# A change to a kernel

A Trainium2 kernel in raw Bass. Each change is traced through the code before it is run; then its result is given, and at the end why.

## The inputs

From the reference program:

~~~python
D_MODEL = 1024
BATCH = 1
SEQ = 512
DEPTH = 1
HEAD_DIM = 64
NORM_EPS = 1e-6
RWKV_HEADS = 8
RWKV_WIDTH = RWKV_HEADS * HEAD_DIM
LORA_DECAY = 64
LORA_AAA = 64
LORA_GATE = 128
RWKV_COLS = 3 * RWKV_WIDTH + LORA_DECAY + LORA_AAA + LORA_GATE
RWKV_SPLITS = (RWKV_WIDTH, 2 * RWKV_WIDTH, 3 * RWKV_WIDTH,
               3 * RWKV_WIDTH + LORA_DECAY, 3 * RWKV_WIDTH + LORA_DECAY + LORA_AAA)
RWKV_GN_EPS = 64e-5
CONV_WIDTH = 512
CONV_K = 3
CONV_COLS = 3 * CONV_WIDTH
ATTN_GROUPS = ((128, 1), (512, 4), (2048, 16))
HEADS_PER_GROUP = 4
ATTN_HEADS = HEADS_PER_GROUP * len(ATTN_GROUPS)
ATTN_WIDTH = ATTN_HEADS * HEAD_DIM
ATTN_COLS = 3 * ATTN_WIDTH
ATTN_OUT_WIDTH = HEADS_PER_GROUP * HEAD_DIM
ALIBI_MAX_EXP = 8.0
N_BRANCH = 3
GATE_COLS = N_BRANCH * D_MODEL
IN_COLS = RWKV_COLS + CONV_COLS + ATTN_COLS + GATE_COLS
IN_SPLITS = (RWKV_COLS, RWKV_COLS + CONV_COLS, RWKV_COLS + CONV_COLS + ATTN_COLS)
D_FF = ((8 * D_MODEL + 767) // 768) * 256
~~~

The reference program's inputs, by name, type and shape:

~~~text
x: float32 [1, 512, 1024]
norm_mix_pre: float32 [1, 1024]
norm_mix_post: float32 [1, 1024]
norm_ffn_pre: float32 [1, 1024]
norm_ffn_post: float32 [1, 1024]
w_in: float32 [1, 1024, 8704]
rwkv_mu: float32 [1, 1792]
rwkv_w0: float32 [1, 512]
rwkv_w_up: float32 [1, 64, 512]
rwkv_a0: float32 [1, 512]
rwkv_a_up: float32 [1, 64, 512]
rwkv_g_up: float32 [1, 128, 512]
rwkv_k_k: float32 [1, 512]
rwkv_k_a: float32 [1, 512]
rwkv_r_k: float32 [1, 8, 64]
rwkv_ln_w: float32 [1, 512]
rwkv_ln_b: float32 [1, 512]
conv_w: float32 [1, 3, 512]
w_branch: float32 [1, 1280, 1024]
w_out: float32 [1, 1024, 1024]
w_ffn_in: float32 [1, 1024, 5632]
w_ffn_out: float32 [1, 2816, 1024]
~~~

## The kernel

This version passes the check below. Parts that the changes do not touch are left out, as marked.

~~~python
import math
from contextlib import ExitStack
import concourse.bass as bass
from concourse import mybir
def hybrid_layer(nc, x, norm_mix_post, norm_ffn_pre, norm_ffn_post, w_in, rwkv_w_up, rwkv_a_up, rwkv_g_up,
                 rwkv_ln_w, rwkv_ln_b, w_branch, w_out, w_ffn_in, w_ffn_out, x_t, channel_params, out, spill):
    F = mybir.dt.float32
    R = mybir.dt.float32r
    I32 = mybir.dt.int32
    ALU = mybir.AluOpType
    ACT = mybir.ActivationFunctionType
    AX = mybir.AxisListType.X
    P = 128
    SEQ, D = x.shape[1], x.shape[2]
    NT = SEQ // P
    KT = D // P
    HD = 64
    RW = rwkv_ln_w.shape[1]
    NH = RW // HD
    NJ = RW // P
    CW = 512
    CJ = CW // P
    HG, NG, NK = 4, 3, 2
# ... lines 24 to 27 left out
    FT = w_ffn_out.shape[1] // P
# ... lines 29 to 32 left out
    CONV_T = 0
# ... lines 34 to 40 left out
    PITCH = SEQ + PAD
    LEVELS = 6
    SC = 256
    SLOT = KT * SC
    N_RWKV = RT * P // SC
    N_WIN = w_in.shape[2] // SC
    PER_T = 6
    LO_PARTS = 4
    S_REST = N_RWKV + NT * PER_T
    N_LEFT = N_WIN - S_REST
    N_MERGE, N_OUT, N_FIN, N_FOUT = D // SC, KT // 2, FT, FT // 2
    S_ATT = N_WIN + 1
# ... lines 53 to 59 stand in the diff
    C_A0 = C_W0 + NJ
    C_KK = C_A0 + NJ
    C_KA = C_KK + NJ
    C_RK = C_KA + NJ
    C_CONV = C_RK + NJ
    C_PRE = C_CONV + 3 * CJ
# ... lines 66 to 69 left out
    PIECES = [(0, 1), (1, 2), (2, 3), (3, 4), (4, 6), (6, KT)]
# ... lines 71 to 73 left out
    with ExitStack() as ctx:
        top = [(nc.sbuf_base + 127) // 128 * 128]
        def size(shape):
            return (4 * math.prod(shape[1:]) + 31) // 32 * 32
        def fixed(name, shape, dt=F):
            t = nc.alloc_sbuf_tensor_at(name, shape, dt, offset=top[0])
            top[0] += size(shape)
            return t
# ... lines 82 to 87 stand in the diff
        causal_chunk = fixed("causal_chunk", [P, 4, HD])
        AT_RUN = top[0]
        chunk_run = fixed("chunk_run", [P, SEQ])
        head_rows = nc.alloc_sbuf_tensor_at("head_rows", [P, 2 * P], F, offset=top[0])
# ... lines 92 to 94 left out
        AT_LORA = top[0]
# ... lines 96 to 102 left out
        def arena(name, shape, offset, dt=F):
            assert ARENA + offset + size(shape) <= nc.sbuf_usable_end, (name, offset)
            return nc.alloc_sbuf_tensor_at(name, shape, dt, offset=ARENA + offset), offset + size(shape)
# ... lines 106 to 110 left out
        AT_Q = up32(ATT_T * PITCH * 4)
        y_c, AT_TAIL = arena("y_c", [P, 2, SEQ], AT_YC)
        causal, _ = arena("causal", [P, 2, P], AT_Q)
        wide_mask, _ = arena("wide_mask", [P, LEVELS, HD], AT_Q + 4 * 2 * P)
# ... lines 115 to 124 left out
        bias_win, _ = arena("bias_win", [P, HG, 2 * P], AT_YC)
# ... lines 126 to 134 left out
        skip_f, _ = arena("skip_f", [P, P], AT_ROWS + 4 * 2 * NJ * P)
        weights, _ = arena("weights", [P, NK, SEQ], AT_TAIL)
# ... lines 137 to 142 left out
        yb_lo, _ = arena("yb_lo", [P, CJ, PITCH], CONV_T * PITCH4, R)
# ... lines 144 to 157 left out
        wt, _ = arena("wt", [P, NH, HD], o)
        cum, o = arena("cum", [P, NJ, P], e)
        tt, _ = arena("tt", [P, NH, HD], e)
# ... lines 161 to 163 left out
        qb, _ = arena("qb", [P, NH, HD // 2], o)
        sq, o = arena("sq", [P, NJ, P], e)
        xs, _ = arena("xs", [P, NH, HD], e)
# ... lines 167 to 177 left out
        y_a, _ = arena("y_a", [P, NJ, SEQ], (o + 512 + 511) // 512 * 512)
# ... lines 179 to 186 left out
        assert o <= (AT_TAIL + 4 * (5 * NH * HD + NJ * P + 2 * RW) + 512 + 511) // 512 * 512
        x_in, o = arena("x_in", [P, NT, D], AT_C)
        gain_mix, o = arena("gain_mix", [P, D], o)
        x_gained, o = arena("x_gained", [P, NT, D], o)
# ... lines 191 to 205 stand in the diff
        class Signal:
            def __init__(self, name, per=1):
                self.sem, self.per = ctx.enter_context(nc.semaphore(name)), per
            def at(self, turn=0, k=0):
                return turn * self.per + k + 1
        def sem(name):
            return ctx.enter_context(nc.semaphore(name))
        raw_loaded = [sem("raw_loaded_even"), sem("raw_loaded_odd")]
        hi_ready, lo_ready, slot_used = sem("hi_ready"), sem("lo_ready"), sem("slot_used")
        piece_loaded = [sem(f"piece_loaded_{i}") for i in range(len(PIECES))]
        second_loaded = [sem(f"second_loaded_{i}") for i in range(len(PIECES) - 1)] + [raw_loaded[1]]
# ... lines 217 to 223 left out
        win_loaded, dil_loaded, conv_loaded = sem("win_loaded"), sem("dil_loaded"), sem("conv_loaded")
# ... lines 225 to 230 left out
        gain_ffn_loaded = sem("gain_ffn_loaded")
# ... lines 232 to 237 left out
        turned, h_hi_ready, h_lo_ready = sem("turned"), sem("h_hi_ready"), sem("h_lo_ready")
# ... lines 239 to 246 left out
        xm_ready, lora_ready, gate_ready = Signal("xm_ready"), Signal("lora_ready"), Signal("gate_ready")
        z_done, g_done = Signal("z_done"), Signal("g_done")
        z_ready, sig_ready, sums_run, exps_ready = Signal("z_ready"), Signal("sig_ready"), Signal("sums_run"), Signal("exps_ready")
        kk_ready, sq_ready, ssq_done, ssq_ready = Signal("kk_ready"), Signal("sq_ready"), Signal("ssq_done"), Signal("ssq_ready")
        norm_ready, ops_ready, g_ready, rk_ready = Signal("norm_ready"), Signal("ops_ready"), Signal("g_ready"), Signal("rk_ready")
        toks_done, toks_ready, bonus_done = Signal("toks_done"), Signal("toks_ready"), Signal("bonus_done")
        mt_done, mt_ready = Signal("mt_done", NH // 2), Signal("mt_ready", NH // 2)
        pairs_ready, halves_ready = Signal("pairs_ready"), Signal("halves_ready")
        excess_done, excess_turned = Signal("excess_done", LEVELS - 1), Signal("excess_turned", LEVELS - 2)
        cross_done, cross_ready = Signal("cross_done"), Signal("cross_ready")
        w_done, w_ready = Signal("w_done"), Signal("w_ready")
        x_done, x_ready = Signal("x_done", 2), Signal("x_ready", 2)
        u_done, u_ready = Signal("u_done", 2), Signal("u_ready", 2)
        s_done, s_ready = Signal("s_done", 2), Signal("s_ready", 2)
        y_done = Signal("y_done", 2)
        y_mid, y_sq, y_var = Signal("y_mid"), Signal("y_sq"), Signal("y_var")
        y_std, y_ready, y_turned, y_a_ready = Signal("y_std"), Signal("y_ready"), Signal("y_turned"), Signal("y_a_ready")
# ... lines 264 to 266 left out
        att_merged, pair_merged, merged_ready = sem("att_merged"), sem("pair_merged"), sem("merged_ready")
        branch_read = sem("branch_read")
        z_tile_done, z_root, x1_ready = sem("z_tile_done"), sem("z_root"), sem("x1_ready")
# ... lines 270 to 275 stand in the diff
            return proj[:, j0:j0 + n, lo:lo + width]
        def head_of(gi, hh, which):
            rows, j = slice(HD * (hh % 2), HD * (hh % 2) + HD), hh // 2
# ... lines 279 to 285 left out
        def lo_of(n, q=LO_PARTS - 1):
            return n * LO_PARTS + (q + 1)
# ... lines 288 to 296 left out
        at = lambda h, c: c if h < NH // 2 else 1 - c
# ... lines 298 to 328 left out
        assert SUMS == QUARTER
        top_of = lambda kind, t=slice(0, NT): small[:, 0:NK * NT * HG].rearrange("p (g t h) -> p g t h", g=NK, t=NT)[:, kind, t]
# ... lines 331 to 336 stand in the diff
        def turn_bank(t, half):
            return (0, 2, 0, 0)[t] + half
        def turned_half(t, half):
            return ps[:, turn_bank(t, half)].rearrange("p (k c) -> p k c", c=P)
        class Chain:
            def __init__(self, eng, s):
                self.eng, self.sem, self.base, self.k, self.per, self.turn = eng, s, 0, 0, 0, 0
            def link(self, ins):
                self.k += 1
                ins.then_inc(self.sem, 1)
                self.eng.wait_ge(self.sem, self.turn * self.per + self.base + self.k)
            def loop(self, per):
                self.base, self.k, self.per = self.base + self.k, 0, per
            def begin(self, turn):
                self.turn, self.k = turn, 0
            def end(self, turns):
                assert self.k == self.per, (self.k, self.per)
                self.base, self.k, self.per, self.turn = self.base + self.per * turns, 0, 0, 0
        @block.sync
        def _(sp):
# ... lines 357 to 361 left out
            def load(n, parts):
                b = par(n)
                if not (isinstance(n, int) and n < 2):
                    sp.wait_ge(lo_ready, lo_of(n - 2))
                for dst, src in parts:
                    sp.dma_start(dst, src).then_inc(raw_loaded[b], 16)
# ... lines 368 to 418 left out
            sp.wait_ge(pv_done, N_PAIRS)
            sp.wait_ge(spilled[1 - last], SPILLED[1 - last])
            sp.wait_ge(spilled[last], SPILLED[last] - 16)
            sp.dma_start(g_att[:, 0:KT // 2], gate[2][:, 0:KT // 2]).then_inc(g_att_loaded[0], 16)
            sp.wait_ge(spilled[last], SPILLED[last])
            sp.dma_start(g_att[:, KT // 2:KT], gate[2][:, KT // 2:KT]).then_inc(g_att_loaded[1], 16)
            load_merge(1)
            sp.wait_ge(y_lo_ready, BT)
            load_gates(0)
            load_gates(1)
            for g in range(2, N_MERGE):
                load_merge(g)
                sp.wait_ge(pair_merged, g - 1)
                load_gates(g)
            for m in range(N_OUT):
                par.b = (S_OUT + m) % 2
                load(S_OUT + m, [(half2(par.b), wo[m])])
                if m == 0:
                    sp.wait_ge(slot_used, S_ATT + 1)
                    sp.dma_start(x_in[:], x[0].rearrange("(t p) d -> p t d", p=P)).then_inc(xin_loaded, 16)
                    sp.dma_start(gain_mix[:], norm_mix_post.broadcast_to((P, D))).then_inc(gains_loaded, 16)
                if m == 1:
# ... lines 441 to 456 stand in the diff
            value = 16 * (n // 2 + n % 2 + extra)
            if i is None:
                return value
            return i * (stride // 2 * (32 if n >= S_FIN else 16)) + value
        @block.gpsimd
        def _(pool):
            g = nc.gpsimd
            ch = Chain(pool, pool_chain)
            link = ch.link
            def low(n, b):
                pool.wait_ge(hi_ready, n + 1)
                for q in range(LO_PARTS):
                    c = slice(q * SLOT // LO_PARTS, (q + 1) * SLOT // LO_PARTS)
                    g.tensor_tensor(w_lo[:, b, c], w_raw[:, b, c], w_hi[:, b, c].bitcast(F), ALU.subtract).then_inc(lo_ready, 1)
            for i, (k0, k1) in enumerate(PIECES):
# ... lines 472 to 476 left out
                g.tensor_tensor(w_lo[:, 0, c], w_raw[:, 0, c], w_hi[:, 0, c].bitcast(F),
                                ALU.subtract).then_inc(piece_lo_ready if k1 < KT else lo_ready, 1 if k1 < KT else LO_PARTS)
# ... lines 479 to 530 left out
            g.iota(step_i[:], [[-1, P]], base=0, channel_multiplier=1).then_inc(dist_ready, 1)
            pool.wait_ge(y_a_ready.sem, NT)
            link(g.memset(head_rows[:], 1.0))
            for kind in range(NK):
                rows = head_rows[QUARTER * kind:QUARTER * (kind + 1)]
                link(g.affine_select(out=rows, in_=rows, compare_op=ALU.is_ge, fill=0.0, base=0,
                                     pattern=[[1, 2 * P]], channel_multiplier=-HD))
                last = g.affine_select(out=rows, in_=rows, compare_op=ALU.is_ge, fill=0.0, base=HD - 1,
                                       pattern=[[-1, 2 * P]], channel_multiplier=HD)
                if kind < NK - 1:
# ... lines 541 to 547 stand in the diff
        def _(act):
            s = nc.scalar
            ch = Chain(act, act_chain)
            link = ch.link
            def high(n, loaded, b):
                act.wait_ge(raw_loaded[b], loaded)
                if not (isinstance(n, int) and n < 2):
                    act.wait_ge(slot_used, n - 1)
                s.copy(w_hi[:, b], w_raw[:, b]).then_inc(hi_ready, 1)
            def root_mean_square(src, junk, c, root, squared, n, done):
                s.activation(junk, src, ACT.Square, accum_out=stat[:, c:c + 1]).then_inc(squared, 1)
                act.wait_ge(squared, n)
                s.activation(stat[:, root:root + 1], stat[:, c:c + 1], ACT.Sqrt, bias=stat[:, S_EPS:S_EPS + 1],
                             scale=1.0 / D).then_inc(done, 1)
            def z_root_of(t, turn, slots):
                if t < NT - 1:
                    act.wait_ge(z_tile_done, turn * (NT - 1) + t + 1)
                else:
                    act.wait_ge(slot_used, slots)
# ... lines 567 to 570 left out
            def high_turned(t):
                for half in range(2):
                    act.wait_ge(turned, 2 * t + half + 1)
                    s.copy(a_hi[:, 4 * half:4 * half + 4, t * P:(t + 1) * P], turned_half(t, half)).then_inc(h_hi_ready, 1)
# ... lines 575 to 784 left out
            for t in range(2 * NJ, BT):
                act.wait_ge(y_c_ready, t - 2 * NJ + 1)
                s.copy(y_hi(t), y_part(t)).then_inc(y_hi_ready, 1)
# ... lines 788 to 792 left out
            for g in range(N_MERGE):
# ... lines 794 to 797 left out
                s.copy(a_hi[:, 2 * g:2 * g + 2], merged[:, 2 * g:2 * g + 2]).then_inc(merged_ready, 1)
# ... lines 799 to 805 left out
            high(S_FIN, raw_value(S_FIN), S_FIN % 2)
            high_turned(1)
            z_root_of(2, 0, S_FIN)
            z_root_of(3, 0, S_FIN)
            high_turned(2)
            high(S_FIN + 1, raw_value(S_FIN + 1), (S_FIN + 1) % 2)
# ... lines 812 to 834 stand in the diff
            for t in range(NT + 1):
                if t < NT:
                    z_root_of(t, 1, N_SLOTS)
                if t > 0:
                    act.wait_ge(row_ready, t)
                    act.dma_start(out[0].rearrange("(t p) d -> t p d", p=P)[t - 1], x1[:, t - 1]).then_inc(out_stored, 16)
        @block.vector
        def _(dve):
            v = nc.vector
            ch = Chain(dve, dve_chain)
            link = ch.link
            def add_normed(t, xin, gain, dst, done):
# ... lines 847 to 850 left out
                v.tensor_tensor(dst[:, t], xin[:, t], row[:], ALU.add).then_inc(done, 1)
# ... lines 852 to 856 left out
            for k in range(KT):
                dve.wait_ge(b_hi_ready, k + 1)
                v.scalar_tensor_tensor(out=b_lo[:, k], in0=x_ct[:, k], scalar=pre[k], in1=b_hi[:, k].bitcast(F),
                                       op0=ALU.mult, op1=ALU.subtract).then_inc(b_lo_ready, 1)
# ... lines 861 to 1265 left out
            def x1_of(t):
                link(v.reciprocal(z_rstd(t), sigma(t)))
                v.scalar_tensor_tensor(out=x1[:, t], in0=x1[:, t], scalar=z_rstd(t), in1=x_in[:, t],
                                       op0=ALU.mult, op1=ALU.add).then_inc(x1_ready, 1)
# ... lines 1270 to 1289 left out
            for t in range(NT):
                dve.wait_ge(x1_root, t + 1)
                link(v.tensor_tensor(x_root(t), x_root(t), sigma(t), ALU.mult))
                link(v.reciprocal(x_root(t), x_root(t)))
# ... lines 1294 to 1325 stand in the diff
            for t in range(NT):
                add_normed(t, x1, gain_ffn, x1, row_ready)
        @block.tensor
        def _(pe):
            t_ = nc.tensor
            def three(dst, w0, w1, a0, a1, first, last):
                t_.matmul(dst, w0, a0, start=first, stop=False)
                t_.matmul(dst, w0, a1, start=False, stop=False)
                return t_.matmul(dst, w1, a0, start=False, stop=last)
            def part_ready(n, q):
                pe.wait_ge(lo_ready, lo_of(n, q))
            def by_channel(n, b, bank, ahi, alo, col_tiles=(0, 1)):
                wh = w_hi[:, b].rearrange("p (k c) -> p k c", k=KT)
                wl = w_lo[:, b].rearrange("p (k c) -> p k c", k=KT)
                for m in col_tiles:
                    c = slice(m * P, (m + 1) * P)
                    for k in range(KT):
                        if m == 0 and k % 2 == 0:
                            part_ready(n, k // 2)
                        last = three(ps[:, bank + m], wh[:, k, c], wl[:, k, c], ahi[:, k], alo[:, k], k == 0, k == KT - 1)
                return last
            def by_token(n, b, ahi, alo, first, final, t, ks=(0, 1), ready=False):
                wh = w_hi[:, b].rearrange("p (k c) -> p k c", k=2)
                wl = w_lo[:, b].rearrange("p (k c) -> p k c", k=2)
                s_ = slice(t * P, (t + 1) * P)
                for k in ks:
                    for half in range(2):
                        if not ready:
                            part_ready(n, 2 * k + half)
                        c = slice(half * SEQ, (half + 1) * SEQ)
                        last = three(ps[:, 2 * t + half], ahi(k)[:, s_], alo(k)[:, s_], wh[:, k, c], wl[:, k, c],
                                     first and k == 0, final and k == 1)
                return last
# ... lines 1359 to 1747 left out
            pe.wait_ge(h_lo_ready, 4)
# ... lines 1749 to 1754 left out
            pe.wait_ge(h_lo_ready, 2 * NT)
            first_ffn(late, 0, range(KT))
            first_ffn(late, 1, range(KT)).then_inc(slot_used, 1)
            n, par = S_FIN + 1, (S_FIN + 1) % 2
            by_channel(n, par, 2 * par, a_hi, a_lo, (0,))
            pe.wait_ge(diag_ready, NT)
            for t in range(NT):
# ... lines 1762 to 1784 stand in the diff
_INS = ["x", "norm_mix_post", "norm_ffn_pre", "norm_ffn_post", "w_in", "rwkv_w_up", "rwkv_a_up", "rwkv_g_up", "rwkv_ln_w", "rwkv_ln_b",
        "w_branch", "w_out", "w_ffn_in", "w_ffn_out", "x_t", "channel_params"]
_PARAMS = ["rwkv_mu", "rwkv_w0", "rwkv_a0", "rwkv_k_k", "rwkv_k_a", "rwkv_r_k", "conv_w", "norm_mix_pre", "norm_ffn_pre"]
def kernel(**inputs):
# ... lines 1789 to 1796 left out
    for name in _INS:
        a = _np.ascontiguousarray(laid[name])
        arrays[name] = a
        args.append(nc.dram_tensor(name, a.shape, mybir.dt.from_np(a.dtype), kind="ExternalInput").ap())
    shape = inputs["x"].shape
    args.append(nc.dram_tensor("out", shape, mybir.dt.float32, kind="ExternalOutput").ap())
    args.append(nc.dram_tensor("spill", ((inputs["w_in"].shape[2] - inputs["rwkv_mu"].shape[1]) // 128, 128, shape[1]), mybir.dt.float32, kind="Internal").ap())
# ... lines 1804 to 1806 left out
~~~

## The check

Each version is built for the chip and then run in the instruction-level simulator with its race detector on. The run must end, and the outputs must be finite and agree with the reference within bounds. A version can fail by a data race, a semaphore race, a deadlock, NaN or inf, wrong values, a read of memory that it has not written, or a refusal by the build. The simulator fills memory that was never written with NaN and refuses most reads of bytes that still belong to an earlier tile.

## Change 1, to the kernel above

~~~diff
--- before.py
+++ after.py
@@ -53,7 +53,9 @@
     S_MERGE = [N_WIN] + [S_ATT + g for g in range(1, N_MERGE)]
     S_OUT = N_WIN + N_MERGE + 1
     S_FIN = S_OUT + N_OUT
-    S_FOUT = S_FIN + N_FIN
+    N_PLAIN = 4
+    N_MIX = N_FIN - N_PLAIN
+    S_FOUT = S_FIN + N_PLAIN
     N_SLOTS = S_FOUT + N_FOUT
     C_MU = 0
     C_W0 = C_MU + RT
@@ -82,6 +84,7 @@
         w_raw = fixed("w_raw", [P, 2, SLOT])
         w_hi = fixed("w_hi", [P, 2, SLOT], R)
         w_lo = fixed("w_lo", [P, 2, SLOT], R)
+        AT_A = top[0]
         a_hi = fixed("a_hi", [P, KT, SEQ], R)
         a_lo = fixed("a_lo", [P, KT, SEQ], R)
         ident = fixed("ident", [P, P])
@@ -191,15 +194,42 @@
         gain_pre, o = arena("gain_pre", [P, D], o)
         gain_both, o = arena("gain_both", [P, D], o)
         f_all, o = arena("f_all", [P, FT, SEQ], 0)
-        f_hi, o = arena("f_hi", [P, 2, 2, SEQ], o, R)
-        f_lo, o = arena("f_lo", [P, 2, 2, SEQ], o, R)
-        x1, o = arena("x1", [P, NT, D], 2 * 4 * FT * SEQ)
-        gain_ffn, o = arena("gain_ffn", [P, D], o)
-        f_sig, e = arena("f_sig", [P, SEQ], o)
-        squares, e = arena("squares", [P, D], o)
-        row, _ = arena("row", [P, D], e)
-        f_gate, e = arena("f_gate", [P, SEQ], e)
-        f_up, e = arena("f_up", [P, SEQ], e)
+        BLK, HALF = KT // 2 * P, SEQ // 2
+        N_FORMS = 7
+        A11, S1, A12, S2, RS, S3, A22 = range(N_FORMS)
+        form_hi, form_lo = [], []
+        for i in range(N_FORMS):
+            t, o = arena(f"form_hi_{i}", [P, KT // 2, HALF], o, R)
+            form_hi.append(t)
+            t, o = arena(f"form_lo_{i}", [P, KT // 2, HALF], o, R)
+            form_lo.append(t)
+        AT_FORM = lambda i: 4 * FT * SEQ + i * 4 * KT * HALF
+        x1, _ = arena("x1", [P, NT, D], o)
+        squares, row_at = arena("squares", [P, D], AT_FORM(S3))
+        row, _ = arena("row", [P, D], row_at)
+        gain_ffn, _ = arena("gain_ffn", [P, D], AT_FORM(A22))
+        f_hi, f_lo = [], []
+        for i in range(2):
+            t, o = arena(f"f_hi_{i}", [P, 2, SEQ], AT_FORM(i), R)
+            f_hi.append(t)
+            t, o = arena(f"f_lo_{i}", [P, 2, SEQ], o, R)
+            f_lo.append(t)
+        a_norm, _ = arena("a_norm", [P, KT, SEQ], 4 * SEQ * 6)
+        s_raw, _ = arena("s_raw", [P, 4, KT // 2, HALF], 4 * SEQ * 14)
+        f_sig, o = arena("f_sig", [P, SEQ], AT_FORM(A22))
+        f_gate, o = arena("f_gate", [P, SEQ], o)
+        f_up, o = arena("f_up", [P, SEQ], o)
+        def turned_over(name, shape, offset, dt=F):
+            assert offset + size(shape) <= 2 * 4 * KT * SEQ
+            return nc.alloc_sbuf_tensor_at(name, shape, dt, offset=AT_A + offset), offset + size(shape)
+        late_hi, o = turned_over("late_hi", [P, 2, 3 * BLK], 0, R)
+        late_lo, o = turned_over("late_lo", [P, 2, 3 * BLK], o, R)
+        t4_raw, o = turned_over("t4_raw", [P, BLK], o)
+        gate_1, o = turned_over("gate_1", [P, HALF], o)
+        gate_2, o = turned_over("gate_2", [P, HALF], o)
+        up_2, o = turned_over("up_2", [P, HALF], o)
+        q5_sb, o = turned_over("q5_sb", [P, 2, HALF], o)
+        t12_raw = nc.alloc_sbuf_tensor_at("t12_raw", [P, 2 * BLK], F, offset=AT_RUN)
         x1_wide, o = arena("x1_wide", [P, NT, D], 0)
         z_gained, o = arena("z_gained", [P, 2, D], o)
         ps = ctx.enter_context(nc.psum_tensor("ps", [P, 8, SEQ], F))
@@ -270,6 +300,51 @@
         f_gate_ready, f_read = sem("f_gate_ready"), sem("f_read")
         silu_sig, f_act_ready, f_hi_ready, f_lo_ready = sem("silu_sig"), sem("f_act_ready"), sem("f_hi_ready"), sem("f_lo_ready")
         row_ready = sem("row_ready")
+        class Later:
+            def __init__(self, earlier, used):
+                self.sem, self.base = earlier, used
+        def after_turns(signal):
+            return Later(signal.sem, NT * signal.per)
+        a_copied = Later(conv_loaded, 16)
+        a_summed = [Later(sem(f"a_summed_{i}"), 0) for i in range(2)]
+        mix_loaded = [Later(second_loaded[i], 16) for i in range(2, 4)]
+        late_lo_landed = [Later(sem(f"late_lo_landed_{i}"), 0) for i in range(2)]
+        lo_groups = [[A11], [S1, A12], [S2, RS, S3], [A22]]
+        lo_group_landed = [sem(f"form_lo_landed_{i}") for i in range(len(lo_groups))]
+        group_of = lambda f: [f in group for group in lo_groups].index(True)
+        a_normed = after_turns(xm_ready)
+        s_made = after_turns(lora_ready)
+        form_hi_ready = after_turns(gate_ready)
+        form_neg_ready = after_turns(z_done)
+        b_hi_made = after_turns(g_done)
+        b_lo_made = after_turns(z_ready)
+        t1_made = after_turns(sig_ready)
+        t2_made = after_turns(sums_run)
+        t3_made = after_turns(exps_ready)
+        t4_made = after_turns(kk_ready)
+        t12_hi_made = after_turns(sq_ready)
+        t12_lo_made = after_turns(ssq_done)
+        t4_hi_made = after_turns(ssq_ready)
+        t4_lo_made = after_turns(norm_ready)
+        late_hi_made = after_turns(ops_ready)
+        late_neg_made = after_turns(g_ready)
+        late_lo_first = after_turns(rk_ready)
+        p1_done = after_turns(toks_done)
+        q5_done = after_turns(toks_ready)
+        c11_done = after_turns(bonus_done)
+        u2_done = after_turns(pairs_ready)
+        c12_done = after_turns(halves_ready)
+        u3_done = after_turns(cross_done)
+        c21_done = after_turns(cross_ready)
+        p1_kept = after_turns(w_done)
+        q5_kept = after_turns(w_ready)
+        y_less = after_turns(y_mid)
+        sig1_ready = after_turns(y_sq)
+        sig2_ready = after_turns(y_var)
+        gate1_made = after_turns(y_std)
+        f1_made = after_turns(y_turned)
+        gate2_made = after_turns(u_done)
+        up2_made = after_turns(s_done)
         SPILLED = [16 * sum(1 for n in range(N_RWKV, N_WIN) if (n - N_RWKV) % 2 == b) for b in range(2)]
         block = ctx.enter_context(nc.Block())
         def cols(j0, n=1, lo=PAD, width=SEQ):
@@ -331,6 +406,19 @@
         sum_of = lambda kind, t=slice(0, NT): small[:, SUMS:SUMS + NK * NT * HG].rearrange("p (g t h) -> p g t h", g=NK, t=NT)[:, kind, t]
         less_top = lambda u: small[:, 2 * SUMS + NT * (u % 4):2 * SUMS + NT * (u % 4) + NT]
         row_scale = g_up
+        EARLY, LATE = slice(0, HALF), slice(HALF, SEQ)
+        K1, K2 = slice(0, KT // 2), slice(KT // 2, KT)
+        a_block = {A11: a_norm[:, K1, EARLY], A12: a_norm[:, K2, EARLY], A22: a_norm[:, K2, LATE]}
+        s_block = {S1: s_raw[:, 0], S2: s_raw[:, 1], S3: s_raw[:, 2], RS: s_raw[:, 3]}
+        form_raw = lambda f: a_block[f] if f in a_block else s_block[f]
+        FORM_ORDER = [A11, S1, A12, S2, RS, S3, A22]
+        mix_buf = lambda s: (S_FOUT + s) % 2
+        x_bank = lambda s: (4, 1, 5)[s % 3]
+        y_mix_bank = lambda s: 6 + s % 2
+        z_mix_bank = lambda s: 2 + s % 2
+        x_ps = lambda s: ps[:, x_bank(s), 0:HALF]
+        y_ps = lambda s: ps[:, y_mix_bank(s), 0:HALF]
+        c11_ps = lambda s: ps[:, z_mix_bank(s), 0:HALF]
         row_diag = lora_up[:].rearrange("p (t c) -> p t c", t=NT)
         row_ones = chunk_run[:, 0:P]
         z_of = lambda t: ps[:, 2 * t:2 * t + 2].rearrange("p a b -> p (a b)")
@@ -441,16 +529,37 @@
                     sp.wait_ge(slot_used, S_OUT)
                     sp.wait_ge(pair_merged, N_MERGE)
                     sp.dma_start(gain_pre[:], norm_ffn_pre.broadcast_to((P, D))).then_inc(gains_loaded, 16)
-            sp.dma_start(gain_ffn[:], norm_ffn_post.broadcast_to((P, D))).then_inc(gain_ffn_loaded, 16)
-            wf2 = w_ffn_in[0].rearrange("(k p) (half n two c) -> n two half p k c", p=P, c=P, half=2, two=2)
-            with sp.Fori(0, N_FIN // 2, 1) as i:
-                for b in range(2):
-                    par.b = (S_FIN + b) % 2
-                    dst = w_raw[:, par.b].rearrange("p (k half c) -> p k half c", k=KT, half=2)
-                    load(i * 2 + (S_FIN + b), [(dst[:, :, 0], wf2[i, b, 0]), (dst[:, :, 1], wf2[i, b, 1])])
+            wf2 = w_ffn_in[0].rearrange("(k p) (half n c) -> n half p k c", p=P, c=P, half=2)
+            for n in range(N_PLAIN):
+                par.b = (S_FIN + n) % 2
+                dst = w_raw[:, par.b].rearrange("p (k half c) -> p k half c", k=KT, half=2)
+                if n == 2:
+                    sp.wait_ge(h_hi_ready, 2 * NT)
+                    sp.dma_start(a_norm[:], a_hi[:].bitcast(F)).then_inc(a_copied.sem, 16)
+                load(S_FIN + n, [(dst[:, :, 0], wf2[n, 0]), (dst[:, :, 1], wf2[n, 1])])
+            def mix_raw_free(s):
+                sp.wait_ge(b_lo_made.sem, b_lo_made.base + s + 1)
+                sp.wait_ge(t4_made.sem, t4_made.base + s + 1)
+                if s == 0:
+                    sp.wait_ge(late_lo_first.sem, late_lo_first.base + 1)
+                else:
+                    sp.wait_ge(late_lo_landed[s % 2].sem, late_lo_landed[s % 2].base + 16 * ((s + 1) // 2))
+            for s in range(N_MIX):
+                if s < 2:
+                    sp.wait_ge(lo_ready, lo_of(S_FOUT + s - 2))
+                else:
+                    mix_raw_free(s - 2)
+                dst = w_raw[:, mix_buf(s)].rearrange("p (half k c) -> p half k c", k=KT, half=2)
+                for half in range(2):
+                    sp.dma_start(dst[:, half], wf2[N_PLAIN + s, half]).then_inc(mix_loaded[s % 2].sem, 16)
             for m in range(N_FOUT):
                 par.b = (S_FOUT + m) % 2
+                if m < 2:
+                    mix_raw_free(N_MIX - 2 + m)
                 load(S_FOUT + m, [(half2(par.b), wd[m])])
+                if m == 1:
+                    sp.wait_ge(c21_done.sem, c21_done.base + N_MIX)
+                    sp.dma_start(gain_ffn[:], norm_ffn_post.broadcast_to((P, D))).then_inc(gain_ffn_loaded, 16)
             sp.wait_ge(out_stored, 16 * NT)
         def raw_value(n, i=None, stride=2):
             extra = sum(1 for m in range(S_FIN, min(n + 1, S_FOUT)) if m % 2 == n % 2)
@@ -541,7 +650,51 @@
                     link(last)
             last.then_inc(dist_ready, 1)
             pool.wait_ge(dist_ready, 3)
-            with pool.Fori(S_REST // 2 + 1, N_SLOTS // 2, 1) as i:
+            with pool.Fori(S_REST // 2 + 1, (S_FIN + 1) // 2, 1) as i:
+                for b in range(2):
+                    low(i * 2 + b, b)
+            def form_low(f):
+                pool.wait_ge(form_neg_ready.sem, form_neg_ready.base + FORM_ORDER.index(f) + 1)
+                pool.dma_start(form_lo[f][:], form_raw(f), accum_op=ALU.add).then_inc(lo_group_landed[group_of(f)], 16)
+            def b_low(s):
+                b = mix_buf(s)
+                pool.wait_ge(b_hi_made.sem, b_hi_made.base + s + 1)
+                g.tensor_tensor(w_lo[:, b, 0:2 * BLK], w_raw[:, b, 0:2 * BLK], w_hi[:, b, 0:2 * BLK].bitcast(F),
+                                ALU.subtract).then_inc(b_lo_made.sem, 1)
+            def t12_low(s):
+                b = mix_buf(s)
+                pool.wait_ge(t12_hi_made.sem, t12_hi_made.base + s + 1)
+                g.tensor_tensor(w_lo[:, b, 2 * BLK:], t12_raw[:], w_hi[:, b, 2 * BLK:].bitcast(F),
+                                ALU.subtract).then_inc(t12_lo_made.sem, 1)
+            def late_low(s):
+                pool.wait_ge(late_neg_made.sem, late_neg_made.base + s)
+                pool.dma_start(late_lo[:, s % 2, 0:2 * BLK], w_raw[:, mix_buf(s), 2 * BLK:],
+                               accum_op=ALU.add).then_inc(late_lo_landed[s % 2].sem, 16)
+            low(S_FIN + 1, (S_FIN + 1) % 2)
+            pool.wait_ge(a_copied.sem, a_copied.base + 16)
+            pool.wait_ge(h_lo_ready, 2 * NT)
+            for half, k in enumerate((K1, K2)):
+                pool.dma_start(a_norm[:, k], a_lo[:, k].bitcast(F), accum_op=ALU.add).then_inc(a_summed[half].sem, 16)
+            low(S_FIN + 2, (S_FIN + 2) % 2)
+            form_low(A11)
+            low(S_FIN + 3, (S_FIN + 3) % 2)
+            form_low(S1)
+            form_low(A12)
+            b_low(0)
+            form_low(S2)
+            t12_low(0)
+            form_low(RS)
+            form_low(S3)
+            b_low(1)
+            t12_low(1)
+            late_low(1)
+            form_low(A22)
+            for n in range(N_MIX - 2):
+                b_low(n + 2)
+                t12_low(n + 2)
+                late_low(n + 2)
+            low(S_FOUT, S_FOUT % 2)
+            with pool.Fori((S_FOUT + 1) // 2, N_SLOTS // 2, 1) as i:
                 for b in range(2):
                     low(i * 2 + b, b)
         @block.scalar
@@ -812,23 +965,127 @@
             high_turned(3)
             for t in range(NT):
                 x1_root_of(t)
-            def ffn_in(i):
-                for b in range(2):
-                    n = i * 2 + b
-                    act.wait_ge(f_gate_ready, n + 1)
-                    s.activation(f_sig[:], f_gate[:], ACT.Sigmoid).then_inc(silu_sig, 1)
-                    high(n + S_FIN + 2, raw_value(S_FIN + 2 + b, i) if not isinstance(i, int) else raw_value(S_FIN + 2 + b + 2 * i),
-                         (S_FIN + b) % 2)
+            def plain_sigmoid(n):
+                act.wait_ge(f_gate_ready, n + 1)
+                s.activation(f_sig[:], f_gate[:], ACT.Sigmoid).then_inc(silu_sig, 1)
+            def plain_high(n):
+                high(S_FIN + n, raw_value(S_FIN + n), (S_FIN + n) % 2)
+            def form_high(f):
+                if f in a_block:
+                    act.wait_ge(a_normed.sem, a_normed.base + 2 if f == A11 else 4)
+                else:
+                    act.wait_ge(s_made.sem, s_made.base + (S1, S2, S3, RS).index(f) + 1)
+                s.copy(form_hi[f][:], form_raw(f)).then_inc(form_hi_ready.sem, 1)
+                s.activation(form_lo[f][:], form_raw(f), ACT.Copy, scale=-1.0).then_inc(form_neg_ready.sem, 1)
+            def b_high(m):
+                b = mix_buf(m)
+                act.wait_ge(mix_loaded[m % 2].sem, mix_loaded[m % 2].base + 32 * (m // 2 + 1))
+                if m < 2:
+                    act.wait_ge(slot_used, S_FOUT + m - 1)
+                else:
+                    act.wait_ge(c11_done.sem, c11_done.base + m - 1)
+                s.copy(w_hi[:, b, 0:2 * BLK], w_raw[:, b, 0:2 * BLK]).then_inc(b_hi_made.sem, 1)
+            def t12_high(m):
+                act.wait_ge(t2_made.sem, t2_made.base + m + 1)
+                if m >= 2:
+                    act.wait_ge(u2_done.sem, u2_done.base + m - 1)
+                s.copy(w_hi[:, mix_buf(m), 2 * BLK:], t12_raw[:]).then_inc(t12_hi_made.sem, 1)
+            def late_high(m):
+                b = mix_buf(m)
+                act.wait_ge(t3_made.sem, t3_made.base + m + 1)
+                if m < 2:
+                    act.wait_ge(slot_used, S_FOUT)
+                else:
+                    act.wait_ge(u3_done.sem, u3_done.base + m - 1)
+                s.copy(late_hi[:, m % 2, 0:2 * BLK], w_raw[:, b, 2 * BLK:]).then_inc(late_hi_made.sem, 1)
+                if m > 0:
+                    s.activation(late_lo[:, m % 2, 0:2 * BLK], w_raw[:, b, 2 * BLK:], ACT.Copy, scale=-1.0).then_inc(late_neg_made.sem, 1)
+            def t4_high(m):
+                act.wait_ge(t4_made.sem, t4_made.base + m + 1)
+                if m < 2:
+                    act.wait_ge(slot_used, S_FOUT)
+                else:
+                    act.wait_ge(c21_done.sem, c21_done.base + m - 1)
+                s.copy(late_hi[:, m % 2, 2 * BLK:], t4_raw[:]).then_inc(t4_hi_made.sem, 1)
+            def keep_p1(m):
+                act.wait_ge(p1_done.sem, p1_done.base + m + 1)
+                if m < 2:
+                    act.wait_ge(f_read, N_PLAIN - 1)
+                else:
+                    act.wait_ge(gate1_made.sem, gate1_made.base + m - 1)
+                s.copy(c11_ps(m), x_ps(m)).then_inc(p1_kept.sem, 1)
+            def keep_q5(m):
+                act.wait_ge(q5_done.sem, q5_done.base + m + 1)
+                if m < 2:
+                    act.wait_ge(slot_used, S_FOUT)
+                else:
+                    act.wait_ge(up2_made.sem, up2_made.base + m - 1)
+                s.copy(q5_sb[:, m % 2], y_ps(m)).then_inc(q5_kept.sem, 1)
+            def sigmoid_1(m):
+                act.wait_ge(c11_done.sem, c11_done.base + m + 1)
+                if m > 0:
+                    act.wait_ge(f1_made.sem, f1_made.base + m)
+                s.activation(gate_1[:], c11_ps(m), ACT.Sigmoid).then_inc(sig1_ready.sem, 1)
+            def sigmoid_2(m):
+                act.wait_ge(c21_done.sem, c21_done.base + m + 1)
+                if m > 0:
+                    act.wait_ge(f_act_ready, N_PLAIN + m)
+                s.activation(gate_2[:], x_ps(m), ACT.Sigmoid).then_inc(sig2_ready.sem, 1)
             def f_high(m):
                 act.wait_ge(f_act_ready, 2 * m + 2)
                 if m >= 2:
                     act.wait_ge(slot_used, S_FOUT + m - 1)
-                s.copy(f_hi[:, m % 2], f_all[:, 2 * m:2 * m + 2]).then_inc(f_hi_ready, 1)
-            with act.Fori(0, N_FIN // 2 - 1, 1) as i:
-                ffn_in(i)
-            f_high(0)
-            f_high(1)
-            ffn_in(N_FIN // 2 - 1)
+                else:
+                    freed = (p1_done, q5_done)[m]
+                    act.wait_ge(freed.sem, freed.base + N_MIX)
+                s.copy(f_hi[m % 2][:], f_all[:, 2 * m:2 * m + 2]).then_inc(f_hi_ready, 1)
+            def first_out_high(m):
+                act.wait_ge(u2_done.sem, u2_done.base + N_MIX - 1 + m)
+                high(S_FOUT + m, raw_value(S_FOUT + m), (S_FOUT + m) % 2)
+            plain_sigmoid(0)
+            plain_high(2)
+            form_high(A11)
+            plain_sigmoid(1)
+            plain_high(3)
+            form_high(S1)
+            form_high(A12)
+            plain_sigmoid(2)
+            b_high(0)
+            form_high(S2)
+            t12_high(0)
+            form_high(RS)
+            form_high(S3)
+            b_high(1)
+            plain_sigmoid(3)
+            keep_p1(0)
+            t12_high(1)
+            keep_q5(0)
+            late_high(0)
+            t4_high(0)
+            sigmoid_1(0)
+            late_high(1)
+            form_high(A22)
+            for n in range(N_MIX):
+                if n > 0:
+                    sigmoid_1(n)
+                if n + 2 < N_MIX:
+                    b_high(n + 2)
+                if n + 1 < N_MIX:
+                    keep_p1(n + 1)
+                if n + 2 < N_MIX:
+                    t12_high(n + 2)
+                else:
+                    first_out_high(n + 2 - N_MIX)
+                if n > 0:
+                    sigmoid_2(n - 1)
+                if n + 1 < N_MIX:
+                    t4_high(n + 1)
+                    keep_q5(n + 1)
+                if n + 2 < N_MIX:
+                    late_high(n + 2)
+                else:
+                    f_high(n + 2 - N_MIX)
+            sigmoid_2(N_MIX - 1)
             for m in range(2, N_FOUT):
                 high(S_FOUT + m, raw_value(S_FOUT + m), (S_FOUT + m) % 2)
                 f_high(m)
@@ -1294,32 +1551,115 @@
                 v.tensor_scalar(row_diag[:, t], ident[:], x_root(t), None, ALU.mult).then_inc(diag_ready, 1)
             dve.wait_ge(rows_spread, 1)
             link(v.tensor_copy(row_scale[:], ps[:, 4]))
-            def ffn_in(i):
-                for b in range(2):
-                    n = i * 2 + b
-                    bank = (S_FIN + b) % 2 * 2
-                    dve.wait_ge(slot_used, n + S_FIN + 1)
-                    v.tensor_tensor(f_gate[:], ps[:, bank], row_scale[:], ALU.mult).then_inc(f_gate_ready, 1)
-                    v.tensor_tensor(f_up[:], ps[:, bank + 1], row_scale[:], ALU.mult).then_inc(f_read, 1)
-                    dve.wait_ge(f_read, n + 1)
-                    link(v.tensor_tensor(f_up[:], f_up[:], f_gate[:], ALU.mult))
-                    dve.wait_ge(silu_sig, n + 1)
-                    by_pair = f_all[:].rearrange("p (n two) t -> p n two t", two=2)
-                    v.tensor_tensor(by_pair[:, i, b], f_up[:], f_sig[:], ALU.mult).then_inc(f_act_ready, 1)
-                    dve.wait_ge(f_act_ready, n + 1)
+            def plain_act(n):
+                bank = (S_FIN + n) % 2 * 2
+                dve.wait_ge(slot_used, n + S_FIN + 1)
+                v.tensor_tensor(f_gate[:], ps[:, bank], row_scale[:], ALU.mult).then_inc(f_gate_ready, 1)
+                v.tensor_tensor(f_up[:], ps[:, bank + 1], row_scale[:], ALU.mult).then_inc(f_read, 1)
+                dve.wait_ge(f_read, n + 1)
+                link(v.tensor_tensor(f_up[:], f_up[:], f_gate[:], ALU.mult))
+                dve.wait_ge(silu_sig, n + 1)
+                v.tensor_tensor(f_all[:, n], f_up[:], f_sig[:], ALU.mult).then_inc(f_act_ready, 1)
+                dve.wait_ge(f_act_ready, n + 1)
+            def norm(j):
+                if j % 2 == 0:
+                    dve.wait_ge(a_summed[j // 2].sem, a_summed[j // 2].base + 16)
+                k = slice(2 * j, 2 * j + 2)
+                v.tensor_tensor(a_norm[:, k], a_norm[:, k], row_scale[:].unsqueeze(1).broadcast_to((P, 2, SEQ)),
+                                ALU.mult).then_inc(a_normed.sem, 1)
+            def mixed_forms():
+                dve.wait_ge(a_normed.sem, a_normed.base + 4)
+                late_1, late_2 = a_norm[:, K1, LATE], a_norm[:, K2, LATE]
+                v.tensor_tensor(s_block[S1], late_1, late_2, ALU.subtract).then_inc(s_made.sem, 1)
+                dve.wait_ge(s_made.sem, s_made.base + 1)
+                v.tensor_tensor(s_block[S2], s_block[S1], a_block[A11], ALU.subtract).then_inc(s_made.sem, 1)
+                v.tensor_tensor(s_block[S3], a_block[A11], late_1, ALU.subtract).then_inc(s_made.sem, 1)
+                dve.wait_ge(s_made.sem, s_made.base + 2)
+                v.tensor_tensor(s_block[RS], s_block[S2], a_block[A12], ALU.add).then_inc(s_made.sem, 1)
+            def raw_block(s, i):
+                return w_raw[:, mix_buf(s), i * BLK:(i + 1) * BLK]
+            def t12(s):
+                dve.wait_ge(mix_loaded[s % 2].sem, mix_loaded[s % 2].base + 32 * (s // 2 + 1))
+                if s > 0:
+                    dve.wait_ge(t12_lo_made.sem, t12_lo_made.base + s)
+                    dve.wait_ge(t4_made.sem, t4_made.base + s)
+                v.tensor_tensor(t12_raw[:, 0:BLK], raw_block(s, 0), raw_block(s, 2), ALU.add).then_inc(t1_made.sem, 1)
+                dve.wait_ge(t1_made.sem, t1_made.base + s + 1)
+                v.tensor_tensor(t12_raw[:, BLK:], t12_raw[:, 0:BLK], raw_block(s, 3), ALU.add).then_inc(t2_made.sem, 1)
+            def t3(s):
+                v.tensor_tensor(raw_block(s, 2), raw_block(s, 2), raw_block(s, 3), ALU.add).then_inc(t3_made.sem, 1)
+            def t4(s):
+                dve.wait_ge(t2_made.sem, t2_made.base + s + 1)
+                if s > 0:
+                    dve.wait_ge(t4_lo_made.sem, t4_lo_made.base + s)
+                v.tensor_tensor(t4_raw[:], t12_raw[:, BLK:], raw_block(s, 1), ALU.add).then_inc(t4_made.sem, 1)
+            def t4_low(s):
+                dve.wait_ge(t4_hi_made.sem, t4_hi_made.base + s + 1)
+                v.tensor_tensor(late_lo[:, s % 2, 2 * BLK:], t4_raw[:], late_hi[:, s % 2, 2 * BLK:].bitcast(F),
+                                ALU.subtract).then_inc(t4_lo_made.sem, 1)
+            def first_late_low():
+                dve.wait_ge(late_hi_made.sem, late_hi_made.base + 1)
+                v.tensor_tensor(late_lo[:, 0, 0:2 * BLK], w_raw[:, mix_buf(0), 2 * BLK:], late_hi[:, 0, 0:2 * BLK].bitcast(F),
+                                ALU.subtract).then_inc(late_lo_first.sem, 1)
+            def gate_of_1(s):
+                dve.wait_ge(sig1_ready.sem, sig1_ready.base + s + 1)
+                v.tensor_tensor(gate_1[:], c11_ps(s), gate_1[:], ALU.mult).then_inc(gate1_made.sem, 1)
+            def less_u2(s):
+                dve.wait_ge(u2_done.sem, u2_done.base + s + 1)
+                dve.wait_ge(q5_kept.sem, q5_kept.base + s + 1)
+                v.tensor_tensor(y_ps(s), q5_sb[:, s % 2], x_ps(s), ALU.subtract).then_inc(y_less.sem, 1)
+            def act_1(s):
+                dve.wait_ge(c12_done.sem, c12_done.base + s + 1)
+                dve.wait_ge(gate1_made.sem, gate1_made.base + s + 1)
+                v.tensor_tensor(f_all[:, N_PLAIN + s, EARLY], y_ps(s), gate_1[:], ALU.mult).then_inc(f1_made.sem, 1)
+            def up_of_2(s):
+                dve.wait_ge(u3_done.sem, u3_done.base + s + 1)
+                if s > 0:
+                    dve.wait_ge(f_act_ready, N_PLAIN + s)
+                v.tensor_tensor(up_2[:], q5_sb[:, s % 2], x_ps(s), ALU.subtract).then_inc(up2_made.sem, 1)
+            def act_2(s):
+                dve.wait_ge(sig2_ready.sem, sig2_ready.base + s + 1)
+                v.tensor_tensor(gate_2[:], x_ps(s), gate_2[:], ALU.mult).then_inc(gate2_made.sem, 1)
+                dve.wait_ge(gate2_made.sem, gate2_made.base + s + 1)
+                dve.wait_ge(up2_made.sem, up2_made.base + s + 1)
+                dve.wait_ge(f1_made.sem, f1_made.base + s + 1)
+                v.tensor_tensor(f_all[:, N_PLAIN + s, LATE], up_2[:], gate_2[:], ALU.mult).then_inc(f_act_ready, 1)
             def f_low(m):
                 dve.wait_ge(f_hi_ready, m + 1)
-                v.tensor_tensor(f_lo[:, m % 2], f_all[:, 2 * m:2 * m + 2], f_hi[:, m % 2].bitcast(F),
+                v.tensor_tensor(f_lo[m % 2][:], f_all[:, 2 * m:2 * m + 2], f_hi[m % 2][:].bitcast(F),
                                 ALU.subtract).then_inc(f_lo_ready, 1)
-            ch.loop(2)
-            with dve.Fori(0, N_FIN // 2 - 1, 1) as i:
-                ch.begin(i)
-                ffn_in(i)
-            ch.begin(N_FIN // 2 - 1)
-            f_low(0)
-            f_low(1)
-            ffn_in(N_FIN // 2 - 1)
-            ch.end(N_FIN // 2)
+            plain_act(0)
+            for j in range(4):
+                norm(j)
+            plain_act(1)
+            mixed_forms()
+            plain_act(2)
+            t12(0)
+            t3(0)
+            t4(0)
+            plain_act(3)
+            t12(1)
+            first_late_low()
+            t4_low(0)
+            t3(1)
+            t4(1)
+            for n in range(N_MIX):
+                gate_of_1(n)
+                less_u2(n)
+                if n + 2 < N_MIX:
+                    t12(n + 2)
+                    t3(n + 2)
+                if n > 0:
+                    act_2(n - 1)
+                if n + 1 < N_MIX:
+                    t4_low(n + 1)
+                if n + 2 < N_MIX:
+                    t4(n + 2)
+                act_1(n)
+                up_of_2(n)
+                if n + 2 >= N_MIX:
+                    f_low(n + 2 - N_MIX)
+            act_2(N_MIX - 1)
             for m in range(2, N_FOUT):
                 f_low(m)
             dve.wait_ge(gain_ffn_loaded, 16)
@@ -1762,23 +2102,96 @@
                 last = t_.matmul(ps[:, 4, t * P:(t + 1) * P], row_ones, row_diag[:, t], start=True, stop=True)
             last.then_inc(rows_spread, 1)
             by_channel(n, par, 2 * par, a_hi, a_lo, (1,)).then_inc(slot_used, 1)
-            def ffn_in(i):
-                for b in range(2):
-                    n = i * 2 + b
-                    pe.wait_ge(f_read, n - 1)
-                    par = (S_FIN + b) % 2
-                    by_channel(n + S_FIN, par, 2 * par, a_hi, a_lo).then_inc(slot_used, 1)
-            with pe.Fori(1, N_FIN // 2, 1) as i:
-                ffn_in(i)
-            pe.wait_ge(f_read, N_FIN - 1)
-            last_pair = (S_FOUT - 1) % 2
-            for m in range(N_FOUT):
+            for n in range(2, N_PLAIN):
+                pe.wait_ge(f_read, n - 1)
+                by_channel(n + S_FIN, (S_FIN + n) % 2, 2 * ((S_FIN + n) % 2), a_hi, a_lo).then_inc(slot_used, 1)
+            def block_product(dst, hi, lo, at, f, first):
+                for k in range(KT // 2):
+                    c = slice(at + k * P, at + (k + 1) * P)
+                    t_.matmul(dst, hi[:, c], form_hi[f][:, k], start=first and k == 0, stop=False, skip_group_check=not first)
+                    t_.matmul(dst, hi[:, c], form_lo[f][:, k], start=False, stop=False, skip_group_check=not first)
+                    last = t_.matmul(dst, lo[:, c], form_hi[f][:, k], start=False, stop=k == KT // 2 - 1, skip_group_check=not first)
+                return last
+            def early_product(s, dst, i, f, first=False):
+                b = mix_buf(s)
+                return block_product(dst, w_hi[:, b], w_lo[:, b], i * BLK, f, first)
+            def late_product(s, dst, i, f):
+                return block_product(dst, late_hi[:, s % 2], late_lo[:, s % 2], i * BLK, f, False)
+            def form_ready(s, f):
+                if s == 0:
+                    pe.wait_ge(lo_group_landed[group_of(f)], 16 * len(lo_groups[group_of(f)]))
+            def p1(s):
+                form_ready(s, A11)
+                pe.wait_ge(b_lo_made.sem, b_lo_made.base + s + 1)
+                if s >= 3:
+                    pe.wait_ge(gate2_made.sem, gate2_made.base + s - 2)
+                else:
+                    pe.wait_ge(f_read, N_PLAIN if s == 1 else 2)
+                early_product(s, x_ps(s), 0, A11, True).then_inc(p1_done.sem, 1)
+            def q5(s):
+                form_ready(s, S1)
+                pe.wait_ge(t12_lo_made.sem, t12_lo_made.base + s + 1)
+                if s >= 2:
+                    pe.wait_ge(f1_made.sem, f1_made.base + s - 1)
+                early_product(s, y_ps(s), 2, S1, True).then_inc(q5_done.sem, 1)
+            def c11(s):
+                form_ready(s, A12)
+                pe.wait_ge(p1_kept.sem, p1_kept.base + s + 1)
+                early_product(s, c11_ps(s), 1, A12).then_inc(c11_done.sem, 1)
+            def u2(s):
+                form_ready(s, S2)
+                early_product(s, x_ps(s), 3, S2).then_inc(u2_done.sem, 1)
+            def c12(s):
+                form_ready(s, RS)
+                if s == 0:
+                    pe.wait_ge(late_lo_first.sem, late_lo_first.base + 1)
+                else:
+                    pe.wait_ge(late_lo_landed[s % 2].sem, late_lo_landed[s % 2].base + 16 * ((s + 1) // 2))
+                pe.wait_ge(y_less.sem, y_less.base + s + 1)
+                late_product(s, y_ps(s), 1, RS).then_inc(c12_done.sem, 1)
+            def u3(s):
+                form_ready(s, S3)
+                late_product(s, x_ps(s), 0, S3).then_inc(u3_done.sem, 1)
+            def c21(s):
+                form_ready(s, A22)
+                pe.wait_ge(t4_lo_made.sem, t4_lo_made.base + s + 1)
+                pe.wait_ge(up2_made.sem, up2_made.base + s + 1)
+                late_product(s, x_ps(s), 2, A22).then_inc(c21_done.sem, 1)
+            def ffn_out(m, t, ready):
+                last = by_token(S_FOUT + m, (S_FOUT + m) % 2, lambda k: f_hi[m % 2][:, k], lambda k: f_lo[m % 2][:, k],
+                                m == 0, m == N_FOUT - 1, t, ready=ready)
+                return last
+            p1(0)
+            q5(0)
+            c11(0)
+            for s in range(N_MIX - 1):
+                u2(s)
+                p1(s + 1)
+                if s > 0:
+                    c21(s - 1)
+                q5(s + 1)
+                c12(s)
+                u3(s)
+                c11(s + 1)
+            s = N_MIX - 1
+            u2(s)
+            c21(s - 1)
+            pe.wait_ge(f_lo_ready, 1)
+            pe.wait_ge(gate1_made.sem, gate1_made.base + N_MIX)
+            ffn_out(0, 1, False)
+            c12(s)
+            u3(s)
+            pe.wait_ge(gate2_made.sem, gate2_made.base + N_MIX - 1)
+            ffn_out(0, 0, True)
+            c21(s)
+            pe.wait_ge(f1_made.sem, f1_made.base + N_MIX)
+            ffn_out(0, 3, True)
+            pe.wait_ge(gate2_made.sem, gate2_made.base + N_MIX)
+            ffn_out(0, 2, True).then_inc(slot_used, 1)
+            for m in range(1, N_FOUT):
                 pe.wait_ge(f_lo_ready, m + 1)
-                for i, t in enumerate((2, 3, 1 - last_pair, last_pair) if m == 0 else range(NT)):
-                    if m == 0 and t == last_pair:
-                        pe.wait_ge(f_read, N_FIN)
-                    last = by_token(S_FOUT + m, (S_FOUT + m) % 2, lambda k: f_hi[:, m % 2, k], lambda k: f_lo[:, m % 2, k],
-                                    m == 0, m == N_FOUT - 1, t, ready=i > 0)
+                for t in range(NT):
+                    last = ffn_out(m, t, t > 0)
                     if m == N_FOUT - 1 and t < NT - 1:
                         last.then_inc(z_tile_done, 1)
                 last.then_inc(slot_used, 1)
~~~

### Trace

Step 1. Hunks in order.
- Constants: `N_PLAIN = 4`, `N_MIX = N_FIN - N_PLAIN`, `S_FOUT = S_FIN + N_PLAIN`.
- `AT_A` marks the start of a_hi and a_lo.
- Arena: seven hi/lo forms, x1 moved, f_hi and f_lo laid over forms, a_norm and s_raw inside f_all. late_hi, late_lo, t4_raw, gate_1, gate_2, up_2 and q5_sb lie over a_hi/a_lo; t12_raw lies at `AT_RUN`.
- Semaphores: `Later` objects reuse earlier ones from a base, plus new DMA ones.
- Lambdas: x banks 4,1,5; y banks 6,7; z banks 2,3.
- SP: four plain loads, the a_norm copy, 18 mixed loads, output loads.
- Pool: form, B, T12 and late low parts, some by accumulating DMA.
- ACT: high parts, copies of P1 and Q5, sigmoids.
- DVE: four plain activations, norms, forms, T sums, mixed activations.
- PE: two plain products left, seven block products per mixed slot, output matmuls.

Step 2. Numbers. D_FF = (8959 // 768) * 256 = 2816, so FT = 22, N_FIN = 22, N_MIX = 18, N_FOUT = 11. IN_COLS = 1792 + 1536 + 2304 + 3072 = 8704, so N_WIN = 34, S_OUT = 34 + 4 + 1 = 39, S_FIN = 43, S_FOUT = 47, N_SLOTS = 58. mix_buf(0) = 1, mix_buf(1) = 0. Pool's loop from (47+1)//2 = 24 to 29 covers slots 48 to 57, after `low(S_FOUT, ...)` for 47. The counts are consecutive.

Step 3. Is the seven-product algebra right? Let g1,g2,u1,u2 be the weight blocks, a1,a2 the early tokens and l1,l2 the late ones. S1 = l1-l2, S2 = S1-a1, S3 = a1-l1, RS = S2+a2; T1 = g1+u1, T2 = T1+u2, T3 = u1+u2, T4 = T2+g2.
- C11 = g1a1+g2a2, the early gate.
- Q5-U2 = (u1+u2)a1 - u2(l1-l2); adding u2·RS gives u1a1+u2a2, the early up.
- U3 = g1l1 - g1l2 - (u1+u2)l2; Q5-U3 = u1l1+u2l2; U3+T4·l2 = g1l1+g2l2.

The late half comes out too. No wrong formula.

Step 4. Do products that accumulate onto engine-written PSUM add? `c11` uses start=False on bank 2 or 3 after ACT's copy. Plain slots 43 and 45 wrote all columns of those banks, so the written bits are set. The Trainium skill's PSUM page says that ACT and DVE writes leave the bits alone, so the matmul adds. `less_u2` writes the columns that `q5` set. Closed by the earlier matmuls.

Step 5. PSUM reuse.
- x: `p1(3)` waits gate2_made 1, so `act_2(0)` has read bank 4. `p1(1)` in bank 1 waits f_read 4.
- y: `q5(2)` waits f1_made 1.
- z: `keep_p1(2)` waits gate1_made 1, and `keep_p1(0)` waits f_read 3.
- Within a slot, c11 waits p1_kept before u2, c12 waits y_less before u3, and c21 waits up2_made.
- Tail: t=1 waits gate1_made 18, t=0 gate2_made 17 (slot 16 is the last in bank 1), t=3 f1_made 18, t=2 gate2_made 18.

All closed by these waits. Each DVE instruction has at most one PSUM tensor input.

Step 6. Layout over a_hi/a_lo. a_hi is 8*512*4 = 16384 B at AT_A+0 and a_lo is AT_A+16384 to 32768. late_hi is 4*2*1536 = 12288 B at 0; late_lo at 12288 to 24576; t4_raw 2048 B at 24576 to 26624; gate_1, gate_2, up_2 to 29696; q5_sb to 31744. This fits. t4_raw therefore covers a_lo bytes 8192 to 10240, which is exactly `a_lo[:, 4]` (each k is 2048 B).

Step 7. Who last reads a_hi/a_lo, and does each first write wait? The last reader is PE's plain n = 3: `by_channel(n + S_FIN, ..., a_hi, a_lo).then_inc(slot_used, 1)`, bringing slot_used to 47 = S_FOUT.
- `late_high(0)`, `t4_high(0)` and `keep_q5(0)` wait `slot_used, S_FOUT`. Closed.
- `sigmoid_1(0)` waits c11_done, which follows n = 3 on PE. Closed.
- `first_late_low` waits late_hi_made. Closed. `up_of_2(0)` waits u3_done. Closed.
- `t4(0)` waits only `t2_made.base + 1`, then writes `t4_raw[:]`. Open.

Step 8. Does anything before `t4(0)` imply slot_used 47? DVE's order is `plain_act(2)`, `t12(0)`, `t3(0)`, `t4(0)`, `plain_act(3)`. `plain_act(2)` waits `slot_used, n + S_FIN + 1` = 46, so n = 2 is done, and silu_sig 3. ACT's `plain_sigmoid(2)` follows `plain_high(3)`, which asks slot_used 45, and two form copies. `t12(0)` waits mix_loaded[0] for 32; SP issued that load after `lo_ready, lo_of(45)`, the low part of n = 2. t2_made comes from DVE itself. The 47 wait first appears on DVE in `plain_act(3)`, after `t4(0)`. No path from the completion of n = 3 reaches `t4(0)`.

Step 9. Do they overlap in time? PE starts n = 3 after f_read 2 and the low part of slot 46, which Pool issues after `form_low(A11)`; it can follow n = 2 directly. It is 48 matmuls of 512 columns, each k = 4 step reading `alo[:, 4]`, once for col tile 0 and again for col tile 1. At 216 ns each that is at least 10 µs. DVE after slot_used 46 has a few operations of 512 columns in `plain_act(2)`, then t12, t3 and t4, about 6 µs in all. The write falls inside n = 3, and is unordered on any schedule. It could also spoil the gate or up values of slot 46.

Step 10. Remaining places, briefly.
- f_hi[0] over A11 waits p1_done for 18, and f_hi[1] over S1 waits q5_done for 18: closed.
- w_raw reuse goes through `mix_raw_free`, which waits b_lo, t4 and the late low landing: closed.
- late_low(1) waits late_neg_made 1, and its landing count is 16: agrees.
- First trips for a cycle: t4(1) needs t4_lo_made 1, from t4_low(0), after t4_high(0), after n = 3 and t4(0). No cycle.
- t12_raw runs 4 KB from AT_RUN past chunk_run; what stands behind it is left out.

Step 11. Weighing. The forecast is that the race detector reports DVE's write of t4_raw in `t4(0)` against PE's reads of `a_lo[:, 4]` in plain slot 46. It needs no unusual schedule. Less certain are the unseen neighbours of x1 and t12_raw, and the builder's view of accumulating DMAs into float32r.

Verdict before the run: it fails with a data race (chance of passing: 7 in 100).

### Result

The version failed with a data race.

~~~text
RaceCondition: Single-core race (core 0)
WRITE(t4_raw_167) without proper synchronization with prior op READ(a_lo_53) which is PE instruction #3609, but this WRITE is only synchronized with PE instructions through #3571.
Prior Instruction I-7786 :  PE Matmult out=[dt.float32@ps_set+512:[[4096, 128], [1, 512]]] in=[dt.float32r@a_lo_53_set+2048:[[4096, 128], [1, 512]], dt.float32r@w_hi_50_set+1152:[[4096, 128], [1, 128]]] start_tensor_calc=False stop_tensor_calc=False tile_size=(128, 128) tile_position=(0, 0) 
Current Instruction I-3175 : DVE TensorTensor wait:S[sums_run]>=5 out=[dt.float32@t4_raw_167_set:[[512, 128], [1, 512]]] in=[dt.float32@t12_raw_172_set+512:[[1024, 128], [1, 512]], dt.float32@w_raw_49_set+2560:[[4096, 128], [1, 512]]] op=AluOpType.add  update:S[kk_ready]++1
~~~

## Trying a fix

Steps 7 to 9 found this. `sums_run` at 5 is `t4(0)`'s `t2_made` wait; `a_lo_53` plus 2048 elements is k = 4, and `w_hi` plus 1152 is column tile 1, buffer 0, slot 46. PE #3609 lies beyond #3571. `t4(0)` needs `slot_used` at `S_FOUT`.

~~~diff
--- before.py
+++ after.py
@@ -1593,4 +1593,6 @@
                 if s > 0:
                     dve.wait_ge(t4_lo_made.sem, t4_lo_made.base + s)
+                else:
+                    dve.wait_ge(slot_used, S_FOUT)
                 v.tensor_tensor(t4_raw[:], t12_raw[:, BLK:], raw_block(s, 1), ALU.add).then_inc(t4_made.sem, 1)
             def t4_low(s):
~~~

The wait orders the first write of `t4_raw` after every read of slot 46; later turns follow on DVE. No cycle arises: slot 46 needs `f_read` 2, its raw load, ACT's `plain_high(3)` and Pool's low part, none of which needs `t4(0)`. Counts and space stay unchanged. The remaining risk is a second fault hidden by the first, likely around the moved `x1`, `squares`, `t12_raw`, or the accumulating DMAs. Chance of passing: 66 in 100.

The patched version passed the check.

The run confirms that the new wait in `t4(0)` removes the race and hides no second fault that the check sees; it was not run on a chip. It cures the fault, giving up the overlap of `t4(0)` with slot 46's matmuls. Also worth mending: in `a_normed.base + 2 if f == A11 else 4` the 4 lacks the base, itself 4. A12 and A22 are ordered through the earlier wait on `s_made`.

## Why change 1 failed

The deciding rule is in the code and the message: the first write to reused bytes must be ordered after the last read of what they held. Before the change nothing was laid over `a_hi` and `a_lo` in these lines, so the reads of slot 46 had no later writer to fear. The Trainium skill's architecture page calls engines independent and unsynchronised access a real hazard, so a chip could feed overwritten values into slot 46 (not run).

The trace in hindsight. Steps 6 to 8 decided it: the overlay on `a_lo[:, 4]`, the `slot_used` 47 that the other first writes reach, and `t4(0)` left with 46.

One clause of step 10 is false: what stands behind `chunk_run` is partly printed. `head_rows` is placed at `top[0]` right after it, at `AT_RUN` + 2048, and `t12_raw` covers its 1024 B; the readers of `head_rows`, and lines 92 to 94, which may place more behind it, are left out. This does not touch the verdict.

Step 9's microseconds, and so its "falls inside n = 3", are an estimate. The message shows missing order, not timing, and the skill's 216 ns is for bf16 matmuls.

Step 11 left doubts about the neighbours of `x1` and `t12_raw`, and about accumulating DMAs into float32r. The patched version keeps those lines, so they drew no objection from the build or simulator; for a chip that settles nothing.

To carry over. When scratch buffers are laid over an operand that the tensor engine still reads, list each buffer's first write and find the wait that puts it after the last matmul reading those bytes. A wait on the writer's own earlier results does not do it.
